# A change to a kernel

A Trainium2 kernel in raw Bass. Each change is traced through the code before it is run; then its result is given, and at the end why.

## The inputs

From the reference program:

~~~python
D_MODEL = 1024
BATCH = 1
SEQ = 256
DEPTH = 1
CHUNK = 64
Q_BLOCK = 128
SB_HEADS = 8
SB_HEAD_DIM = 64
DA_HEADS = 4
DA_HEAD_DIM = 64
SB_WIDTH = SB_HEADS * SB_HEAD_DIM
DA_WIDTH = DA_HEADS * 2 * DA_HEAD_DIM
IN_WIDTH = 3 * SB_WIDTH + 3 * DA_WIDTH
N_BRANCH = 2
ROPE_THETA = 500000.0
ROPE_DIM = DA_HEAD_DIM // 4
D_FF = ((8 * D_MODEL // 3 + 255) // 256) * 256
EPS = 1e-6
NEG_INF = -1e30
DEPTH_2 = 2
N_A = DEPTH_2 // 2
N_B = DEPTH_2 - N_A
RMS_EPS = 1e-6
FOX_HEADS = 16
FOX_HEAD_DIM = D_MODEL // FOX_HEADS
FOX_WIDTH = FOX_HEADS * FOX_HEAD_DIM
MLA_HEADS = 16
MLA_NOPE = 64
MLA_ROPE = 32
MLA_V = 64
KV_RANK = 4 * MLA_V
Q_RANK = 12 * MLA_V
ROPE_THETA_2 = 10000.0
D_FF_2 = ((8 * D_MODEL // 3 + 255) // 256) * 256
_drawn_inputs = setup_inputs
def setup_inputs(seed=0):
    out = dict(first_inputs(seed))
    for name, value in second_inputs(seed + 1).items():
        if name != "x":
            out[name + "_2"] = value
    return out
def setup_inputs(seed=0):
    import zlib
    import numpy as np
    out = dict(_drawn_inputs(seed))
    spreads = {}
    factors = {'g_q': 4.433,
     'g_k': 5.702,
     'lam_q1': 8.0,
     'lam_k2': 2.751,
     'g_sub': 4.644,
     'b_gate': 8.0,
     'g_ffn': 3.568,
     'attn_norm_2': 6.24,
     'ffn_norm_2': 3.477,
     'kv_norm_2': 8.0,
     'ckv_norm_2': 8.0,
     'cq_norm_2': 8.0,
     'final_norm_2': 2.785}
    for name, (base, spread) in spreads.items():
        noise = np.random.default_rng([zlib.crc32(name.encode()), seed]).standard_normal(out[name].shape)
        drawn = base * np.exp(spread * noise) if base else spread * noise
        out[name] = __import__('jax').numpy.asarray(drawn.astype(out[name].dtype))
    for name, factor in factors.items():
        out[name] = (out[name] * factor).astype(out[name].dtype)
    return out
~~~

## The kernel

This version passes the check below. Parts that the changes do not touch are left out, as marked.

~~~python
from contextlib import ExitStack
import numpy as np
import concourse.bass as bass
from concourse import mybir
P = 128
TOK = 256
D = 1024
NC = D // P
DFF = ((8 * D // 3 + 255) // 256) * 256
NG = DFF // 256
SLAB = 1024
SLOTS = 6
# ... lines 13 to 15 left out
HEADS = 16
# ... lines 17 to 19 left out
SB, DA, GATE, BRANCH, WOUT, FFN1 = 0, 12, 24, 40, 48, 56
FOX = FFN1 + 6 * NG
FOXO = FOX + 24
# ... lines 23 to 27 left out
UQ = UV + 2
MLAO = UQ + 12
FFN3 = MLAO + 8
# ... lines 31 to 38 left out
V_LAM = 91
V_BF = V_LAM + 256
V_WF = V_BF + 16
V_END = V_WF + 128
# ... lines 43 to 50 left out
C_MCAUSAL = 1408
C_COS = 1792
C_SIN = 2048
C_COLS = 2304
# ... lines 55 to 61 stand in the diff
    f32, f32r, i32 = mybir.dt.float32, mybir.dt.float32r, mybir.dt.int32
    ALU, ACT = mybir.AluOpType, mybir.ActivationFunctionType
    with ExitStack() as ctx:
        def sb(name, shape, dt=f32):
            return ctx.enter_context(nc.sbuf_tensor(name, shape, dt))
        def sem(name):
            return ctx.enter_context(nc.semaphore(name))
        stage = sb("stage", [P, SLOTS, SLAB])
        w_hi = sb("w_hi", [P, SLOTS, SLAB], f32r)
        w_lo = sb("w_lo", [P, SLOTS, SLAB], f32r)
        xT = sb("xT", [P, NC, TOK])
        a_hi = sb("a_hi", [P, NC, TOK], f32r)
        a_lo = sb("a_lo", [P, NC, TOK], f32r)
        arena = sb("arena", [P, 10240])
        arena_r = sb("arena_r", [P, 8192], f32r)
        vec = sb("vec", [P, V_END])
        con = sb("con", [P, C_END])
        rB = sb("rB", [P, TOK])
        rQ = sb("rQ", [P, TOK])
        rKV = sb("rKV", [P, TOK])
        r_col = sb("r_col", [P, 2])
        sq = sb("sq", [P, 2 * TOK])
        pos = sb("pos", [P, TOK], i32)
        o_raw = sb("o_raw", [P, 2, TOK])
        forget = sb("forget", [P, 96])
        sumsq = sb("sumsq", [P, TOK])
        trig = sb("trig", [P, TOK])
        soft_s = sb("soft_s", [P, 2, 384])
        soft_p = sb("soft_p", [P, 2, 384])
        soft_t = sb("soft_t", [P, 2, 384])
        tmp = sb("tmp", [P, 6, TOK])
        small = sb("small", [P, 64])
        bank = [ctx.enter_context(nc.psum_tensor(f"bank{i}", [P, 512], f32)) for i in range(8)]
        def span(t, a, n):
            return t[:, a:a + n]
# ... lines 97 to 99 left out
        sb_v = span(arena, 2048, 1024).rearrange("p (t n) -> p t n", t=2)
        da_q, da_k = chunks(arena, 3072, 4), chunks(arena, 4096, 4)
        da_v = span(arena, 5120, 1024).rearrange("p (t n) -> p t n", t=2)
        gates = chunks(arena, 6144, 16)
        fox_q, fox_k = chunks(arena, 0, 8), chunks(arena, 2048, 8)
        fox_v = span(arena, 4096, 2048).rearrange("p (t n) -> p t n", t=2)
        mla_q, mla_k = chunks(arena, 0, 16), chunks(arena, 4096, 16)
        mla_v = span(arena, 8192, 2048).rearrange("p (t n) -> p t n", t=2)
        cq, ckv = chunks(arena, 8192, 6), chunks(arena, 8192 + 1536, 2)
        k_rope = span(arena, 3840, TOK)
# ... lines 110 to 112 left out
        fo_hi, fo_lo = chunks(arena_r, 0, 8), chunks(arena_r, 2048, 8)
        pick = span(arena_r, 4096, 2048).rearrange("p (h t) -> p h t", t=P)
        decay = span(arena_r, 6144, TOK)
        cq_hi, cq_lo = chunks(arena_r, 0, 6), chunks(arena_r, 1536, 6)
# ... lines 117 to 125 stand in the diff
        lam_sum, lam_exp, neg_lam, g_sub, neg_b = (small[:, 0:2], small[:, 2:4], small[:, 4:5], small[:, 5:6],
                                                   small[:, 48:64])
        s_max, s_neg, s_sum, s_inv = small[:, 8:16], small[:, 16:24], small[:, 24:32], small[:, 32:40]
        in_x = [sem(f"in_x{i}") for i in range(4)]
        in_vec, in_con, in_pos, out_done = (sem(n) for n in ("in_vec", "in_con", "in_pos", "out_done"))
# ... lines 131 to 137 stand in the diff
            sem(n) for n in ("z_done", "z_log", "z_sp", "z_masked", "incl_done", "a_exp", "a_masked",
                             "sbo_done", "sbo_hi", "sbo_lo"))
        g_taken, g_scaled, g_ready, branch_taken = (sem(n) for n in ("g_taken", "g_scaled", "g_ready", "branch_taken"))
        pair_sq, pair_sum, pair_r, pair_n, rot_done, pair_ready = (
            sem(n) for n in ("pair_sq", "pair_sum", "pair_r", "pair_n", "rot_done", "pair_ready"))
        lam_ready, lamx_ready, lamc_ready = sem("lam_ready"), sem("lamx_ready"), sem("lamc_ready")
        ds_done, ds_taken, ds_exp, dp_ready, dt_done, dt_taken, do_done, do_taken, dms_done, dr_ready, \
            dn_ready, do_hi, do_lo = (
                sem(n) for n in ("ds_done", "ds_taken", "ds_exp", "dp_ready", "dt_done", "dt_taken", "do_done",
                                 "do_taken", "dms_done", "dr_ready", "dn_ready", "do_hi", "do_lo"))
        mix_ready, mhi_ready, mlo_ready = sem("mix_ready"), sem("mhi_ready"), sem("mlo_ready")
        acc_done = sem("acc_done")
        gu_scaled, silu_ready, ff_made, ffhi_ready, fflo_ready = (
            sem(n) for n in ("gu_scaled", "silu_ready", "ff_made", "ffhi_ready", "fflo_ready"))
        wf_ready, wfhi_ready, f_done, f_abs, f_log, f_ready, c_done, pick_ready, chi_ready, decay_ready = (
            sem(n) for n in ("wf_ready", "wfhi_ready", "f_done", "f_abs", "f_log", "f_ready", "c_done", "pick_ready",
                             "chi_ready", "decay_ready"))
        s_done, s_taken, p_exp, p_ready, t_done, t_taken, o_done, o_hi, o_lo = (
            sem(n) for n in ("s_done", "s_taken", "p_exp", "p_ready", "t_done", "t_taken", "o_done", "o_hi", "o_lo"))
        lat_raw, lathi_ready, latlo_ready, latsum_done, latr_ready, latcol_done, latcol_ready = (
            sem(n) for n in ("lat_raw", "lathi_ready", "latlo_ready", "latsum_done", "latr_ready", "latcol_done",
                             "latcol_ready"))
        uq_taken, rq_ready, uk_taken, uv_taken, rope_ready, krope_ready = (
            sem(n) for n in ("uq_taken", "rq_ready", "uk_taken", "uv_taken", "rope_ready", "krope_ready"))
        krope2_ready, fin_made = sem("krope2_ready"), sem("fin_made")
        trig_arg, trig_ready = sem("trig_arg"), sem("trig_ready")
        out_ready, pout_ready, fin_squared = sem("out_ready"), sem("pout_ready"), sem("fin_squared")
        sq_made, sq_added, sq_first = sem("sq_made"), sem("sq_added"), sem("sq_first")
        silu_scaled, trig_signed = sem("silu_scaled"), sem("trig_signed")
        pick_clear = sem("pick_clear")
        dve_step, act_step = sem("dve_step"), sem("act_step")
# ... lines 169 to 182 left out
        def gain(m, c):
            return span(vec, V_GAIN + 8 * m + c, 1)
# ... lines 185 to 202 left out
        def add_index(m):
            return 7 * m + (6 if m > 4 else 0)
# ... lines 205 to 208 left out
        def _(sp):
            for n in range(SLOTS):
                sp.dma_start(stage[:, n, :], slab_d[n]).then_inc(loaded[n], 16)
                if n == 0:
                    sp.dma_start(vec[:, :], vec_d).then_inc(in_vec, 16)
                    for i in range(4):
                        sp.dma_start(xT[:, 2 * i:2 * i + 2, :], xT_d[:, 2 * i:2 * i + 2, :]).then_inc(in_x[i], 16)
# ... lines 216 to 219 left out
            with sp.Fori(1, rounds) as i:
                for c in range(SLOTS):
                    sp.wait_ge(lo_made, i * SLOTS + (c + 1 - SLOTS))
                    sp.dma_start(stage[:, c, :], slab_d[bass.ds(i * SLOTS + c, 1)].rearrange("a p n -> p (a n)")
                                 ).then_inc(loaded[c], 16)
            for n in range(rounds * SLOTS, NSLAB):
                sp.wait_ge(lo_made, n + 1 - SLOTS)
                sp.dma_start(stage[:, n % SLOTS, :], slab_d[n]).then_inc(loaded[n % SLOTS], 16)
            for c in range(NC):
# ... lines 229 to 233 left out
            sp.wait_ge(out_done, 16 * NC)
        @block.tensor
        def _(pe):
            def mm(out, lhsT, rhs, start):
                return nc.tensor.matmul(out, lhsT, rhs, start=start, stop=True, skip_group_check=True)
            def by_weights(slot, col, out, x_hi, x_lo, start):
                hi, lo = w_hi[:, slot, col:col + P], w_lo[:, slot, col:col + P]
                mm(out, hi, x_hi, start)
                mm(out, hi, x_lo, False)
                return mm(out, lo, x_hi, False)
            def by_tokens(hi, lo, out, x_hi, x_lo, start):
                mm(out, x_hi, hi, start)
                mm(out, x_lo, hi, False)
                return mm(out, x_hi, lo, False)
            def column_slab(n, slot, out, hi=a_hi, lo=a_lo, split=None, base=0):
                pe.wait_ge(lo_made, n + 1)
                for k in range(NC):
                    if split is not None:
# ... lines 252 to 264 stand in the diff
                        pe.wait_ge(lo_made, n + j + 1)
                    last = by_weights((n + j) % SLOTS, c * P, acc(c), *xs[j], False)
                    if c == NC - 1:
                        last.then_inc(slab_done, 1)
                    if c in (1, 3, 5) and j:
                        last.then_inc(acc_done, 1)
            def norm_sum(m):
                pe.wait_ge(in_con, 16)
                pe.wait_ge(sq_added, add_index(m) + 7)
                mm(half(7, 0), ones, sumsq[:, :], True).then_inc(sum_done, 1)
            def norm_cols(source, ready, count, out, done):
                pe.wait_ge(ready, count)
                for t in range(2):
                    last = mm(out[:, t:t + 1], source[0:1, t * P:(t + 1) * P], con[0:1, C_ONES:C_ONES + 1], True)
                last.then_inc(done, 1)
            def qkv_slab(J, c, n, m):
                slot = n % SLOTS
                if c < 4:
                    if J:
                        pe.wait_ge(qk_taken, 4 * J + c - 3)
                    first = J in (0, 4) and c == 0
                    column_slab(n, slot, half(QK_BANK[c], 0), split=alo_ready if first else None,
# ... lines 287 to 289 left out
                if J and c == 4:
                    pe.wait_ge(v_taken, J)
# ... lines 292 to 298 left out
            def sb_scores(h):
                r, c, b = slice(64 * (h % 2), 64 * (h % 2) + 64), h // 2, bank[6 + h % 2]
                pe.wait_ge(qk_taken, 8)
# ... lines 302 to 304 left out
                mm(b[:, 256:384], sb_k[r, c, P:TOK], sb_q[r, c, P:TOK], False).then_inc(z_done, 1)
            def sb_between(h):
# ... lines 307 to 310 left out
                mm(b[:, 256:384], con[:, C_TRI:C_TRI + P], sp_[:, 256:384], False).then_inc(incl_done, 1)
# ... lines 312 to 314 left out
            def sb_values(h):
                c = h // 2
                pe.wait_ge(v_taken, 2)
# ... lines 318 to 322 left out
            def da_norm_sum(p):
# ... lines 324 to 326 left out
                mm(bank[0][:, :], con[:, C_PAIR:C_PAIR + P], sq[:, :], True).then_inc(pair_sum, 1)
            def da_rotate(p):
# ... lines 329 to 331 left out
                else:
                    pe.wait_ge(v_taken, 4)
                mm(bank[3][:, :], con[:, C_ROT:C_ROT + P], da_pair(p), True).then_inc(rot_done, 1)
# ... lines 335 to 347 left out
            def da_turn(h):
# ... lines 349 to 351 left out
                turn(soft_p[:, 0, :], bank[0]).then_inc(dt_done, 1)
            def da_values(h):
                pe.wait_ge(v_taken, 4)
# ... lines 355 to 360 left out
            def da_out_sum(h):
                pe.wait_ge(do_taken, h + 1)
                mm(half(1, 0), ones, sq[:, 0:TOK], True).then_inc(dms_done, 1)
            def scores(g):
                q, k, _ = soft(g)
                if g < HEADS:
                    pe.wait_ge(qk_taken, 16 + 4 * (g // 4 + 1))
                    pe.wait_ge(decay_ready, 2)
                else:
                    pe.wait_ge(uq_taken, g % HEADS + 1)
                    pe.wait_ge(uk_taken, 2)
                    pe.wait_ge(krope_ready, g % HEADS // 8 + 1)
                    pe.wait_ge(krope2_ready, g % HEADS // 8 + 1)
# ... lines 374 to 385 left out
            def turned(g):
# ... lines 387 to 389 left out
                turn(soft_p[:, g % 2, :], bank[7]).then_inc(t_done, 1)
            def outputs(g):
                h, c = g % HEADS, g // 2
                _, _, v = soft(g)
                if g < HEADS:
                    pe.wait_ge(v_taken, 4 + g // 4 + 1)
                pe.wait_ge(t_taken, g + 1)
                if g % 2 == 0 and c:
                    pe.wait_ge(o_lo, c)
                values(v, h, 64, soft_t[:, g % 2, :], half(5, 0)[64 * (g % 2):64 * (g % 2) + 64, :]
                       ).then_inc(o_done, 1)
            def attend(n):
                for at, steps in ((SB_AT, {2: sb_values, 0: sb_scores, 1: sb_between}),
                                  (DA_AT, {0: da_scores, 2: da_turn, 3: da_values, 4: da_out_sum}),
                                  (SOFT_AT, {2: outputs, 0: scores, 1: turned})):
                    for lag, step in steps.items():
                        if n - lag in at:
                            step(at[n - lag])
            def ffn_round(f, base, i, first=False, last=False):
                for p in range(2):
                    n, q = base + 6 * i + 2 * p, 22 * f + 2 * i + p
                    if not (first and f == 0):
                        pe.wait_ge(gu_scaled, q - 1)
                    column_slab(n, (base + 2 * p) % SLOTS, half(4 + 2 * p, 0),
                                split=alo_ready if first and p == 0 else None, base=8 * (2 * f + 1))
                    if not (first and f == 0):
                        pe.wait_ge(ff_made, q - 1)
                    if first and p:
                        pe.wait_ge(r_ready, 2 * f + 2)
                    column_slab(n + 1, (base + 2 * p + 1) % SLOTS, half(5 + 2 * p, 0))
                    if first and p == 0:
                        norm_sum(2 * f + 1)
                xs = [(ff_hi[:, p, :], ff_lo[:, p, :]) for p in range(2)]
                n, q = base + 6 * i + 4, 22 * f + 2 * i
                if last:
                    last_rows(n, xs, [(fflo_ready, q + 1), (fflo_ready, q + 2)])
                    return
                for p in range(2):
                    pe.wait_ge(fflo_ready, q + p + 1)
                    row_slab(n + p, (base + 4 + p) % SLOTS, *xs[p], first and p == 0)
            def ffn(f, base):
                ffn_round(f, base, 0, first=True)
# ... lines 432 to 445 stand in the diff
                    qkv_slab(J, c, n, 0)
                    if n == 3:
                        norm_sum(0)
                    if n == 4:
                        norm_cols(rB, r_ready, 1, bank[7][:, 256:258], col_done)
# ... lines 451 to 455 left out
            for c in range(16):
                n = GATE + c
                if c >= 2:
                    pe.wait_ge(g_taken, c - 1)
                else:
                    pe.wait_ge(qk_taken, 16)
                column_slab(n, n % SLOTS, half(GATE_BANK[c % 2], 0))
                if c < 4:
                    da_norm_sum(c)
                if 2 <= c < 6:
                    da_rotate(c - 2)
                attend(n)
            for s in range(8):
# ... lines 469 to 475 stand in the diff
                    pe.wait_ge(do_lo, 4)
                if s % 4 >= 2:
                    pe.wait_ge(branch_taken, s - 1)
                pe.wait_ge(lo_made, n + 1)
                hi, lo, b = (ob_hi, ob_lo, branch_bank(s)) if side else (oa_hi, oa_lo, branch_bank(s))
                for e in range(2):
                    for k in range(4):
# ... lines 483 to 489 stand in the diff
                    n = FOX + 6 * (J - 4) + c
                    qkv_slab(J, c, n, 2)
                    if n == FOX + 1:
                        norm_sum(2)
                    if n == FOX + 2:
                        norm_cols(rB, r_ready, 3, bank[7][:, 256:258], col_done)
                    if n == FOX + 3:
                        pe.wait_ge(wf_ready, 1)
                        pe.wait_ge(col_ready, 2)
# ... lines 499 to 507 stand in the diff
                        for r in (0, 64):
                            out = bank[7][r:r + 16, 256:512]
                            mm(out, forget[:, 64:80], con[:, C_TRIF:C_TRIF + TOK], True)
# ... lines 511 to 519 stand in the diff
                if i >= 4:
                    pe.wait_ge(lat_raw, i - 3)
                if i < 6:
                    column_slab(n, n % SLOTS, lat_bank(i), split=alo_ready if i == 0 else None, base=32)
                else:
                    column_slab(n, n % SLOTS, lat_bank(i), b_hi, b_lo, split=blo_ready if i == 6 else None)
                if i == 1:
                    norm_sum(4)
                if i == 6:
                    pe.wait_ge(sq_added, add_index(5) - 1)
                    mm(half(7, 0), ones, sumsq[:, :], True).then_inc(latsum_done, 1)
            pe.wait_ge(latlo_ready, 8)
            for e in range(4):
# ... lines 533 to 538 left out
                for k in range(2):
                    for c in range(4):
                        if e < 2:
                            last = by_weights(m % SLOTS, 512 * k + P * c, half(banks[c // 2], c % 2),
                                              ckv_hi[:, k, :], ckv_lo[:, k, :], k == 0 and c % 2 == 0)
                        elif c < 2:
                            w, x = slice(512 * k, 512 * k + 512), (slice(None), k, slice(c * P, c * P + P))
                            last = by_tokens(w_hi[:, m % SLOTS, w], w_lo[:, m % SLOTS, w],
                                             bank[banks[c]][:, :], ckv_hi[x], ckv_lo[x], k == 0)
                last.then_inc(slab_done, 1)
                if e == 0:
                    pe.wait_ge(sq_added, add_index(5))
                    pe.wait_ge(latr_ready, 1)
                    mm(half(7, 0), ones, sumsq[:, :], True).then_inc(latsum_done, 1)
                if e == 1:
                    norm_cols(rKV, latr_ready, 2, bank[7][:, 256:258], latcol_done)
            for s in range(12):
# ... lines 556 to 559 left out
                for j in range(8):
# ... lines 561 to 564 left out
                        pe.wait_ge(uk_taken, 2)
                    if b == 0 and h >= 4:
                        pe.wait_ge(uq_taken, h - 3)
                    last = by_weights(n % SLOTS, j * P, uq_out(h), cq_hi[:, b, :], cq_lo[:, b, :],
# ... lines 569 to 576 stand in the diff
                if c == 0:
                    pe.wait_ge(ff_made, 22 * 3)
                last = mm(half(7, 0), ones, squared[:, c, :], c == 0)
            last.then_inc(sum_done, 1)
        @block.scalar
        def _(act):
            steps = [0]
            def chain(ins):
                steps[0] += 1
                ins.then_inc(act_step, 1)
                act.wait_ge(act_step, steps[0])
            def split_hi(n, slot, turn):
                act.wait_ge(loaded[slot], 16 * (turn + 1))
                nc.scalar.activation(w_hi[:, slot, :], stage[:, slot, :], ACT.Copy).then_inc(hi_made, 1)
            def next_hi(n):
                if n + SLOTS < NSLAB:
                    act.wait_ge(slab_done, n + 1)
                    split_hi(n + SLOTS, n % SLOTS, n // SLOTS + 1)
            def inverse_rms(out, sums, count):
                chain(nc.scalar.activation(out, sums, ACT.Ln, scale=1.0 / count, bias=eps[0:out.shape[0], :]))
                return nc.scalar.activation(out, out, ACT.Exp, scale=-0.5)
            def log1p_exp(t, sign=1.0):
                chain(nc.scalar.activation(t, t, ACT.Exp, scale=sign))
# ... lines 600 to 605 left out
            def squares(m, chunks_):
                for c in chunks_:
                    if c == 0:
                        nc.scalar.activation(sumsq[:, :], xT[:, c, :], ACT.Square).then_inc(sq_first, 1)
                    else:
                        square(xT[:, c, :], add_index(m) + c - 1)
            def norm_start(m):
                for c in range(NC):
                    act.wait_ge(x_ready, 8 * (m - 1) + c + 1)
# ... lines 615 to 620 left out
            def v_out(J, v, n):
# ... lines 622 to 627 left out
                last.then_inc(v_taken, 1)
            def split_out(out, h, done, count, ready, dst):
                if h % 2:
                    act.wait_ge(done, count)
                    nc.scalar.activation(dst, out, ACT.Copy).then_inc(ready, 1)
            def latent_split(i):
                raw, g, hi, _ = latent(i)
                act.wait_ge(lat_raw, i + 1)
                nc.scalar.activation(hi, raw, ACT.Copy, scale=g).then_inc(lathi_ready, 1)
# ... lines 637 to 647 left out
            def sb_exp(h):
                act.wait_ge(incl_done, h + 1)
                nc.scalar.activation(soft_t[:, h % 2, :], bank[6 + h % 2][:, 0:384], ACT.Exp).then_inc(a_exp, 1)
# ... lines 651 to 660 left out
            def da_turned(h):
                act.wait_ge(dt_done, h + 1)
                nc.scalar.activation(soft_t[:, h % 2, :], bank[0][:, 0:384], ACT.Copy).then_inc(dt_taken, 1)
# ... lines 664 to 667 left out
            def da_out_norm(h):
                act.wait_ge(dms_done, h + 1)
                inverse_rms(tmp[:, 4, :], half(1, 0), P).then_inc(dr_ready, 1)
            def da_out(h):
                act.wait_ge(dn_ready, h + 1)
                nc.scalar.activation(ob_hi[:, h, :], tmp[:, 5, :], ACT.Copy).then_inc(do_hi, 1)
# ... lines 674 to 681 left out
            def turned(g):
                act.wait_ge(t_done, g + 1)
                nc.scalar.activation(soft_t[:, g % 2, :], bank[7][:, 0:384], ACT.Copy).then_inc(t_taken, 1)
# ... lines 685 to 694 left out
            def rows_out(base):
                for n in range(base, base + NC):
                    next_hi(n) if n < base + NC - 2 else None
                    attend(n)
                attend(base + NC)
                attend(base + NC + 1)
            def ffn_round(f, base, i, first=False, last=False):
                for c in range(6):
                    slot, n, q = (base + c) % SLOTS, base + 6 * i + c, 22 * f + 2 * i + c // 2
# ... lines 704 to 715 left out
                    if c in (1, 3):
                        act.wait_ge(ff_made, q + 1)
                        nc.scalar.activation(ff_hi[:, c // 2, :], tmp[:, 4 + c // 2, :], ACT.Copy
                                             ).then_inc(ffhi_ready, 1)
                    if not last or (c < 4 and f < 2):
                        act.wait_ge(slab_done, n + 1)
                        split_hi(n + SLOTS, slot, i + (base + c) // SLOTS + 1)
            def silu(q, p):
                nc.scalar.activation(tmp[:, 2 + p, :], tmp[:, p, :], ACT.Silu).then_inc(silu_ready, 1)
            def ffn(f, base):
                ffn_round(f, base, 0, first=True)
# ... lines 727 to 730 left out
            def after_rows(base, m):
                norm_start(m)
                for n in (base + NC - 2, base + NC - 1):
# ... lines 734 to 737 left out
            for c in range(NC):
                if c % 2 == 0:
                    act.wait_ge(in_x[c // 2], 16)
                nc.scalar.activation(a_hi[:, c, :], xT[:, c, :], ACT.Copy, scale=gain(0, c)).then_inc(ahi_ready, 1)
# ... lines 742 to 748 stand in the diff
                    norm_end(0)
                if n % 6 == 5:
                    v_out(n // 6, sb_v, n)
                next_hi(n)
# ... lines 753 to 760 left out
            def gates_out(c):
                act.wait_ge(g_scaled, c + 2)
                x = gates[:, c:c + 2, :]
                chain(log1p_exp(x, -1.0))
                nc.scalar.activation(x, x, ACT.Exp, scale=-1.0).then_inc(g_ready, 2)
            for c in range(16):
                n = GATE + c
                if 1 <= c < 5:
# ... lines 769 to 771 left out
                    inverse_rms(tmp[:, 4:6, :].rearrange("p c t -> p (c t)"), bank[0][:, :], 64
                                ).then_inc(pair_r, 1)
                if c < 4:
                    act.wait_ge(qk_taken, 12 if c < 2 else 16)
# ... lines 776 to 796 left out
            for n in range(FOX, FOXO):
# ... lines 798 to 802 left out
                if n == FOX + 4:
                    act.wait_ge(f_abs, 1)
                    log1p_exp(forget[:, 32:64]).then_inc(f_log, 1)
# ... lines 806 to 818 left out
            for i in range(9):
                n = DQ + i
                if i < 4:
                    for c in (2 * i, 2 * i + 1):
                        nc.scalar.activation(b_hi[:, c, :], xT[:, c, :], ACT.Copy, scale=gain(7, c)
                                             ).then_inc(bhi_ready, 1)
# ... lines 825 to 859 left out
            for c in range(NC):
                act.wait_ge(x_ready, 8 * 5 + c + 1)
                nc.scalar.activation(squared[:, c, :], xT[:, c, :], ACT.Square).then_inc(fin_squared, 1)
            for c in range(NC):
                nc.scalar.activation(gained[:, c, :], xT[:, c, :], ACT.Copy, scale=gain(6, c)).then_inc(fin_made, 1)
# ... lines 865 to 867 left out
        def _(dve):
            steps = [0]
            def chain(ins):
                steps[0] += 1
                ins.then_inc(dve_step, 1)
                dve.wait_ge(dve_step, steps[0])
# ... lines 874 to 877 left out
            def minus_hi(out, a, hi):
                return nc.vector.tensor_tensor(out, a, hi.bitcast(f32), ALU.subtract)
            def split_lo(n, slot):
                dve.wait_ge(hi_made, n + 1)
                minus_hi(w_lo[:, slot, :], stage[:, slot, :], w_hi[:, slot, :]).then_inc(lo_made, 1)
# ... lines 883 to 885 left out
            def scaled_lo(out, x, g, hi):
                return nc.vector.scalar_tensor_tensor(out, x, g, hi.bitcast(f32), ALU.mult, ALU.subtract)
# ... lines 888 to 892 left out
            def norm_start(m, last_slab):
                def low(c):
                    dve.wait_ge(ahi_ready, 8 * m + c + 1)
                    scaled_lo(a_lo[:, c, :], xT[:, c, :], gain(m, c), a_hi[:, c, :]).then_inc(alo_ready, 1)
                for c in range(NC):
                    if m:
                        acc_ready(m, c, last_slab)
                        nc.vector.tensor_tensor(xT[:, c, :], xT[:, c, :], acc(c), ALU.add).then_inc(x_ready, 1)
# ... lines 901 to 904 left out
            def column(m, count):
                dve.wait_ge(col_done, count)
                nc.vector.tensor_copy(r_col[:, :], bank[7][:, 256:258]).then_inc(col_ready, 1)
            def qk_out(J, c, n):
# ... lines 909 to 913 left out
                if c < 2 and J < 2:
                    nc.vector.scalar_tensor_tensor(q[:, chunk, :], src, 0.125, rB[:, :], ALU.mult, ALU.mult
                                                   ).then_inc(qk_taken, 1)
                else:
                    times((q, k)[c // 2][:, chunk, :], src, rB[:, :]).then_inc(qk_taken, 1)
            def sb_softplus(h):
                dve.wait_ge(z_log, h + 1)
                nc.vector.scalar_tensor_tensor(soft_p[:, h % 2, :], bank[6 + h % 2][:, 0:384], 0.0,
                                               soft_s[:, h % 2, :], ALU.max, ALU.add).then_inc(z_sp, 1)
            def sb_out(h):
                if h % 2:
                    dve.wait_ge(sbo_hi, h // 2 + 1)
                    minus_hi(oa_lo[:, h // 2, :], half(5, 0), oa_hi[:, h // 2, :]).then_inc(sbo_lo, 1)
# ... lines 927 to 931 left out
            def da_max(h):
# ... lines 933 to 939 left out
                nc.vector.tensor_scalar(s_neg[:, 0:4], s_max[:, 0:4], -0.125, None, ALU.mult).then_inc(ds_taken, 1)
# ... lines 941 to 959 left out
            def da_out_low(h):
                dve.wait_ge(do_hi, h + 1)
                minus_hi(ob_lo[:, h, :], tmp[:, 5, :], ob_hi[:, h, :]).then_inc(do_lo, 1)
# ... lines 963 to 980 left out
            def out_low(g):
                if g % 2:
# ... lines 983 to 985 left out
                    minus_hi(lo[:, c, :], half(5, 0), hi[:, c, :]).then_inc(o_lo, 1)
# ... lines 987 to 995 left out
            def rows_out(base):
                for n in range(base, base + NC + 2):
                    attend_first(n)
                    if n < base + NC - 2:
                        next_lo(n)
                    attend(n)
# ... lines 1002 to 1005 left out
            def ffn_round(f, base, i, first=False, last=False):
                for c in range(6):
                    n, q, p = base + 6 * i + c, 22 * f + 2 * i + c // 2, c // 2
                    if c in (0, 2):
# ... lines 1010 to 1012 left out
                        times(tmp[:, p, :], half(4 + 2 * p, 0), rB[:, :]).then_inc(gu_scaled, 1)
                    if c in (1, 3):
                        dve.wait_ge(silu_ready, q + 1)
                        times(tmp[:, p, :], tmp[:, 2 + p, :], rB[:, :]).then_inc(silu_scaled, 1)
                        dve.wait_ge(silu_scaled, q + 1)
                        dve.wait_ge(slab_done, n + 1)
                        times(tmp[:, 4 + p, :], half(5 + 2 * p, 0), tmp[:, p, :]).then_inc(ff_made, 1)
                    if c == 3 and (first or last):
                        dve.wait_ge(ffhi_ready, q + 1)
                        minus_hi(ff_lo[:, p, :], tmp[:, 4 + p, :], ff_hi[:, p, :]).then_inc(fflo_ready, 1)
                    if not last or c < (4 if f < 2 else LAG):
                        split_lo(n + SLOTS - LAG, (base + c - LAG) % SLOTS)
                    if c == 1 or (c == 3 and not (first or last)):
                        dve.wait_ge(ffhi_ready, q + 1)
                        minus_hi(ff_lo[:, p, :], tmp[:, 4 + p, :], ff_hi[:, p, :]).then_inc(fflo_ready, 1)
            def ffn(f, base):
                ffn_round(f, base, 0, first=True)
# ... lines 1030 to 1038 left out
            for n in range(1, SLOTS - LAG):
                split_lo(n, n)
            for e in range(2):
                q, k = (span(vec, V_LAM + 128 * e + 64 * i, 64) for i in range(2))
                last = nc.vector.tensor_tensor_reduce(out=forget[:, 0:64] if e else tmp[:, 0, 0:64], in0=q, in1=k, scale=1.0,
                                                      scalar=0.0, op0=ALU.mult, op1=ALU.add,
                                                      accum_out=lam_sum[:, e:e + 1])
            last.then_inc(lam_ready, 1)
            nc.vector.tensor_scalar(g_sub, span(vec, V_GSUB, 1), 1.0 - LAMBDA_INIT, None, ALU.mult)
            for n in range(DA):
                if n == 2:
                    for c in range(4):
                        qk_out(0, c, c)
                next_lo(n)
                if n == 3:
                    column(0, 1)
# ... lines 1055 to 1061 stand in the diff
                    dve.wait_ge(lamx_ready, 1)
                    chain(nc.vector.tensor_tensor(neg_lam, lam_exp[:, 1:2], lam_exp[:, 0:1], ALU.subtract))
                    chain(nc.vector.tensor_scalar(neg_lam, neg_lam, -LAMBDA_INIT, None, ALU.add))
                next_lo(n)
# ... lines 1066 to 1068 left out
            def normed_pair(p):
                x = da_pair(p)
                dve.wait_ge(pair_r, p + 1)
                nc.vector.scalar_tensor_tensor(x, x, span(vec, V_GQ + p % 2, 1),
                                               tmp[:, 4:6, :].rearrange("p c t -> p (c t)"), ALU.mult, ALU.mult
                                               ).then_inc(pair_n, 1)
            def rotated_pair(p):
                x, r = da_pair(p), tmp[:, 0:2, :]
                dve.wait_ge(rot_done, p + 1)
                for i in range(2):
                    t = slice(i * TOK, (i + 1) * TOK)
                    times(r[:, i, :], half(3, i), con[:, C_SIN:C_SIN + TOK])
                    last = times(x[:, t], x[:, t], con[:, C_COS:C_COS + TOK])
                chain(last)
                nc.vector.tensor_tensor(x, x, r.rearrange("p c t -> p (c t)"), ALU.add).then_inc(pair_ready, 1)
            for c in range(16):
# ... lines 1085 to 1092 left out
                times(gates[:, c, :], half(GATE_BANK[c % 2], 0), rB[:, :]).then_inc(g_taken, 1)
                dve.wait_ge(g_taken, c + 1)
# ... lines 1095 to 1097 left out
            def mix_low(j):
                dve.wait_ge(mhi_ready, j + 1)
                minus_hi(b_lo[:, 2 * j:2 * j + 2, :], gates[:, 2 * j:2 * j + 2, :], b_hi[:, 2 * j:2 * j + 2, :]
                         ).then_inc(mlo_ready, 1)
# ... lines 1102 to 1121 left out
            chain(nc.vector.tensor_copy(arg, pos[r, :]))
            chain(nc.vector.tensor_scalar(ang, arg, con[r, C_COLS + 1:C_COLS + 2], None, ALU.mult))
            chain(nc.vector.tensor_scalar(turns, ang, 0.15915494309189535, 12582912.0, ALU.mult, ALU.add))
            chain(nc.vector.tensor_scalar(turns, turns, -12582912.0, None, ALU.add))
            for part in TWO_PI:
                chain(nc.vector.scalar_tensor_tensor(ang, turns, -part, ang, ALU.mult, ALU.add))
            chain(nc.vector.tensor_scalar(arg, ang, 3.1415925, -3.1415925, ALU.min, ALU.max))
            chain(minus_abs(arg[0:32, :], ang[0:32, :]))
            nc.vector.tensor_scalar(arg[0:32, :], arg[0:32, :], 1.5707964, None, ALU.add).then_inc(trig_arg, 1)
            rows_out(WOUT)
            after_rows(WOUT, 1)
            ffn(0, FFN1)
            for n in range(FOX, FOXO):
                attend_first(n)
                J, c = 4 + (n - FOX) // 6, (n - FOX) % 6
                if n == FOX + 1:
                    dve.wait_ge(trig_ready, 1)
                    nc.vector.tensor_scalar(trig[r, :], trig[r, :], con[r, C_COLS + 2:C_COLS + 3], None, ALU.mult
                                            ).then_inc(trig_signed, 1)
                if n == FOX + 2:
                    qk_out(4, 0, FOX)
                    qk_out(4, 1, FOX + 1)
                    column(2, 2)
                next_lo(n)
                if n >= FOX + 2 and c < 4:
                    qk_out(J, c, n)
# ... lines 1148 to 1158 stand in the diff
                                                   ALU.min, ALU.subtract).then_inc(f_ready, 1)
                if n == FOX + 5:
                    dve.wait_ge(chi_ready, 1)
                    for a in (0, 64):
                        minus_hi(decay[a + 32:a + 48, :], bank[7][a:a + 16, 256:512], decay[a:a + 16, :]
                                 ).then_inc(decay_ready, 1)
                attend(n)
            rows_out(FOXO)
            after_rows(FOXO, 3)
            ffn(1, FFN2)
            for i in range(9):
# ... lines 1170 to 1179 stand in the diff
                    if j < 8:
                        raw, g, hi, lo = latent(j)
                        times(raw, lat_bank(j), rB[:, :]).then_inc(lat_raw, 1)
                        if j:
                            next_lo(n)
                        dve.wait_ge(lathi_ready, j + 1)
                        scaled_lo(lo, raw, g, hi).then_inc(latlo_ready, 1)
                    else:
                        b = lat_bank(8)
                        times(k_rope[64:96, :], b[64:96, :], trig[64:96, :])
                        chain(times(tmp[64:96, 0, :], b[96:128, :], trig[96:128, :]))
                        chain(nc.vector.tensor_tensor(k_rope[64:96, :], k_rope[64:96, :], tmp[64:96, 0, :], ALU.add))
# ... lines 1192 to 1197 left out
            for e in range(4):
# ... lines 1199 to 1201 left out
                if e in (1, 2):
                    dve.wait_ge(slab_done, UK + e)
                    for c in (0, 2):
                        src = bank[kv_banks(e - 1)[c // 2]]
# ... lines 1206 to 1211 left out
                if e == 1:
                    dve.wait_ge(latcol_done, 1)
                    nc.vector.tensor_copy(r_col[:, :], bank[7][:, 256:258]).then_inc(latcol_ready, 1)
            for s in range(12):
# ... lines 1216 to 1220 left out
                for h in range(8 * s // 6, 8 * (s + 1) // 6):
                    if h == HEADS - 1:
                        dve.wait_ge(krope_ready, 2)
                        dve.wait_ge(krope2_ready, 2)
                    times(mla_q[:, h, :], uq_out(h), rQ[:, :]).then_inc(uq_taken, 1)
# ... lines 1226 to 1228 left out
            rows_out(MLAO)
            after_rows(MLAO, 5)
            ffn(2, FFN3)
            dve.wait_ge(r_ready, 7)
            for c in range(NC):
# ... lines 1234 to 1238 left out
        def _(pool):
            def below(t):
                t = t.rearrange("p (b t) -> p b t", b=3)[:, 0:3:2, :]
                return nc.gpsimd.affine_select(out=t, in_=t, compare_op=ALU.is_gt, fill=0.0, base=0,
                                               pattern=[[0, 2], [1, P]], channel_multiplier=-1)
            def add_squares(start, count, first):
# ... lines 1245 to 1254 stand in the diff
                    pool.wait_ge(z_sp, h + 1)
                    below(soft_p[:, h % 2, :]).then_inc(z_masked, 1)
                    pool.wait_ge(a_exp, h + 1)
                    below(soft_t[:, h % 2, :]).then_inc(a_masked, 1)
            for m in range(1, 5):
                add_squares(add_index(m), 7, m + 1)
                if m == 1:
                    pool.wait_ge(slab_done, WOUT + NC)
                    nc.gpsimd.memset(decay[:, :].bitcast(f32), 0.0)
                    nc.gpsimd.memset(pick[:, :, :].bitcast(f32), 0.0).then_inc(pick_clear, 1)
                    pool.wait_ge(pick_clear, 1)
                    for a in range(0, P, 32):
                        nc.gpsimd.tensor_copy(
# ... lines 1268 to 1274 stand in the diff
            for i in range(2):
                nc.gpsimd.tensor_copy(mla_k[64:96, 8 * i:8 * i + 8, :], half_heads(k_rope[64:96, :])
                                      ).then_inc(krope_ready, 1)
                pool.wait_ge(krope_ready, i + 1)
            add_squares(add_index(5), 7, 8)
            pool.wait_ge(r_ready, 7)
            for c in POOL_CHUNKS:
                pool.wait_ge(fin_made, c + 1)
                nc.gpsimd.tensor_tensor(outT[:, c, :], gained[:, c, :], rB[:, :], ALU.mult).then_inc(pout_ready, 1)
# ... lines 1284 to 1355 left out
def _vectors(a):
# ... lines 1357 to 1362 left out
    wf = a["fox_w_in_2"][0][:, 3072:].reshape(NC, P, 16).transpose(1, 0, 2).reshape(P, 128)
# ... lines 1364 to 1386 left out
~~~

## The check

Each version is built for the chip and then run in the instruction-level simulator with its race detector on. The run must end, and the outputs must be finite and agree with the reference within bounds. A version can fail by a data race, a semaphore race, a deadlock, NaN or inf, wrong values, a read of memory that it has not written, or a refusal by the build. The simulator fills memory that was never written with NaN and refuses most reads of bytes that still belong to an earlier tile.

## Change 1, to the kernel above

~~~diff
--- before.py
+++ after.py
@@ -55,7 +55,7 @@
 C_END = 2307
 SB_AT = {DA + h: h for h in range(8)}
 DA_AT = {GATE + n: h for h, n in enumerate((6, 9, 11, 13))}
-FOX_AT = {FOX + 6 * (j + 1) + i: 4 * j + i for j in range(4) for i in range(4)}
+FOX_AT = {FOX + 6 * j + (4 if j else 6) + i: 4 * j + i for j in range(4) for i in range(4)}
 MLA_AT = {UQ + 1 + h: HEADS + h for h in range(HEADS)}
 SOFT_AT = {**FOX_AT, **MLA_AT}
 def trunk(nc, xT_d, slab_d, vec_d, con_d, pos_d, out_d):
@@ -117,9 +117,9 @@
         ckv_hi, ckv_lo = chunks(arena_r, 3072, 2), chunks(arena_r, 3584, 2)
         b_hi, b_lo = chunks(arena_r, 4096, 8), chunks(arena_r, 6144, 8)
         mo_hi, mo_lo = b_hi, b_lo
-        wf = span(vec, V_WF, 128)
-        wf_hi = sb("wf_hi", [P, 128], f32r)
-        wf_lo = sb("wf_lo", [P, 128], f32r)
+        wf = span(vec, V_WF, 128).rearrange("p (k h) -> p k h", h=HEADS)
+        wf_split = sb("wf_split", [P, NC, 32], f32r)
+        wf_hi, wf_lo = wf_split[:, :, 0:16], wf_split[:, :, 16:32]
         ident = span(con, C_ID, P)
         ones = span(con, C_ONES, P)
         eps = span(con, C_COLS, 1)
@@ -131,7 +131,7 @@
         loaded = [sem(f"loaded{i}") for i in range(SLOTS)]
         hi_made, lo_made, slab_done = sem("hi_made"), sem("lo_made"), sem("slab_done")
         x_ready, ahi_ready, alo_ready = sem("x_ready"), sem("ahi_ready"), sem("alo_ready")
-        bhi_ready, blo_ready = sem("bhi_ready"), sem("blo_ready")
+        bhi_ready, b_scaled, blo_ready = sem("bhi_ready"), sem("b_scaled"), sem("blo_ready")
         sum_done, r_ready, col_done, col_ready = sem("sum_done"), sem("r_ready"), sem("col_done"), sem("col_ready")
         qk_taken, v_taken = sem("qk_taken"), sem("v_taken")
         z_done, z_log, z_sp, z_masked, incl_done, a_exp, a_masked, sbo_done, sbo_hi, sbo_lo = (
@@ -252,13 +252,16 @@
                         pe.wait_ge(split, base + k + 1)
                     last = by_weights(slot, k * P, out, hi[:, k, :], lo[:, k, :], k == 0)
                 last.then_inc(slab_done, 1)
-            def row_slab(n, slot, x_hi, x_lo, first):
+            def row_slab(n, slot, x_hi, x_lo, first, free={}):
                 pe.wait_ge(lo_made, n + 1)
                 for c in range(NC):
+                    if c in free:
+                        pe.wait_ge(*free[c])
                     last = by_weights(slot, c * P, acc(c), x_hi, x_lo, first and c % 2 == 0)
                 last.then_inc(slab_done, 1)
-            def last_rows(n, xs, ready):
-                steps = [(c, j) for j in range(2) for c in range(4)] + [(c, j) for c in range(4, NC) for j in range(2)]
+            def last_rows(n, xs, ready, head=4):
+                steps = [(c, j) for j in range(2) for c in range(head)]
+                steps += [(c, j) for c in range(head, NC) for j in range(2)]
                 for c, j in steps:
                     if c == 0:
                         pe.wait_ge(*ready[j])
@@ -432,14 +435,15 @@
                 with pe.Fori(1, NG - 1) as i:
                     ffn_round(f, base, i)
                 ffn_round(f, base, NG - 1, last=True)
-            def rows_out(base, xs, ready):
+            def rows_out(base, xs, ready, free={}, head=4):
                 for c in range(NC - 2):
                     pe.wait_ge(*ready(c))
-                    row_slab(base + c, (base + c) % SLOTS, *xs(c), c == 0)
+                    row_slab(base + c, (base + c) % SLOTS, *xs(c), c == 0, {} if c else free)
                     attend(base + c)
                 for n in range(base + NC - 2, base + NC + 2):
                     attend(n)
-                last_rows(base + NC - 2, [xs(NC - 2), xs(NC - 1)], [ready(NC - 2), ready(NC - 1)])
+                last_rows(base + NC - 2, [xs(NC - 2), xs(NC - 1)], [ready(NC - 2), ready(NC - 1)],
+                          head)
             for J in range(2):
                 for c in range(6):
                     n = SB + 6 * J + c
@@ -469,7 +473,7 @@
                 n, (j, side) = BRANCH + s, branch(s)
                 if s == 0:
                     pe.wait_ge(sbo_lo, 4)
-                    pe.wait_ge(g_taken, 16)
+                    pe.wait_ge(g_taken, 15)
                 if s == 1:
                     pe.wait_ge(ds_taken, 4)
                 if s == 4:
@@ -483,7 +487,7 @@
                         last = by_weights(n % SLOTS, k * TOK + e * P, half(b, e), hi[:, k, :], lo[:, k, :], k == 0)
                 last.then_inc(slab_done, 1)
                 attend(n)
-            rows_out(WOUT, lambda c: (b_hi[:, c, :], b_lo[:, c, :]), lambda c: (mlo_ready, c // 2 + 1))
+            rows_out(WOUT, lambda c: (b_hi[:, c, :], b_lo[:, c, :]), lambda c: (mlo_ready, c // 2 + 1), head=2)
             ffn(0, FFN1)
             for J in range(4, 8):
                 for c in range(6):
@@ -499,9 +503,9 @@
                         for k in range(NC):
                             for t in range(2):
                                 x = (slice(None), k, slice(t * P, t * P + P))
-                                w = slice(16 * k, 16 * k + 16)
-                                last = by_tokens(wf_hi[:, w], wf_lo[:, w], bank[7][:, 16 * t:16 * t + 16],
-                                                 a_hi[x], a_lo[x], k == 0 and t == 0)
+                                out = bank[7][:, 32 * t:32 * t + 32]
+                                mm(out, a_hi[x], wf_split[:, k, :], k == 0 and t == 0)
+                                last = mm(out, a_lo[x], wf_split[:, k, :], False)
                         last.then_inc(f_done, 1)
                     if n == FOX + 5:
                         pe.wait_ge(f_ready, 1)
@@ -511,9 +515,8 @@
                             last = mm(out[:, P:TOK], forget[:, 80:96], con[:, C_TRIF:C_TRIF + P], False)
                         last.then_inc(c_done, 1)
                     attend(n)
-            pe.wait_ge(qk_taken, 32)
-            pe.wait_ge(v_taken, 8)
-            rows_out(FOXO, lambda c: (fo_hi[:, c, :], fo_lo[:, c, :]), lambda c: (o_lo, c + 1))
+            rows_out(FOXO, lambda c: (fo_hi[:, c, :], fo_lo[:, c, :]), lambda c: (o_lo, c + 1),
+                     free={0: (qk_taken, 32), 6: (v_taken, 8)})
             ffn(1, FFN2)
             for i in range(9):
                 n = DQ + i
@@ -569,8 +572,8 @@
                                       b == 0)
                 last.then_inc(slab_done, 1)
                 attend(n)
-            pe.wait_ge(uq_taken, HEADS)
-            rows_out(MLAO, lambda c: (mo_hi[:, c, :], mo_lo[:, c, :]), lambda c: (o_lo, 8 + c + 1))
+            rows_out(MLAO, lambda c: (mo_hi[:, c, :], mo_lo[:, c, :]), lambda c: (o_lo, 8 + c + 1),
+                     free={0: (uq_taken, 14), 2: (uq_taken, 15), 4: (uq_taken, 16)})
             ffn(2, FFN3)
             for c in range(NC):
                 pe.wait_ge(fin_squared, c + 1)
@@ -742,7 +745,7 @@
             for n, cs in ((1, (0, 1)), (2, (2, 3, 4)), (3, (5, 6, 7)), (4, ()), (5, ())):
                 split_hi(n, n, 0)
                 squares(0, cs)
-            nc.scalar.activation(wf_hi[:, :], wf, ACT.Copy).then_inc(wfhi_ready, 1)
+            nc.scalar.activation(wf_hi, wf, ACT.Copy).then_inc(wfhi_ready, 1)
             for n in range(DA):
                 if n == 0:
                     act.wait_ge(in_con, 16)
@@ -1055,7 +1058,7 @@
                 if n >= 6 and n % 6 < 4:
                     qk_out(n // 6, n % 6, n)
             dve.wait_ge(wfhi_ready, 1)
-            minus_hi(wf_lo[:, :], wf, wf_hi[:, :]).then_inc(wf_ready, 1)
+            minus_hi(wf_lo, wf, wf_hi).then_inc(wf_ready, 1)
             for n in range(DA, GATE):
                 attend_first(n)
                 if n == DA:
@@ -1148,11 +1151,13 @@
                 if n == FOX + 4:
                     dve.wait_ge(f_done, 1)
                     dve.wait_ge(col_ready, 2)
-                    for t in range(2):
-                        last = nc.vector.scalar_tensor_tensor(
-                            forget[:, 16 * t:16 * t + 16], bank[7][:, 16 * t:16 * t + 16], r_col[:, t:t + 1],
-                            span(vec, V_BF, 16), ALU.mult, ALU.add)
-                    chain(last)
+                    for part in range(2):
+                        for t in range(2):
+                            out = forget[:, 16 * t:16 * t + 16]
+                            last = nc.vector.scalar_tensor_tensor(
+                                out, bank[7][:, 32 * t + 16 * part:32 * t + 16 * part + 16], r_col[:, t:t + 1],
+                                out if part else span(vec, V_BF, 16), ALU.mult, ALU.add)
+                        chain(last)
                     minus_abs(forget[:, 32:64], forget[:, 0:32]).then_inc(f_abs, 1)
                     dve.wait_ge(f_log, 1)
                     nc.vector.scalar_tensor_tensor(forget[:, 64:96], forget[:, 0:32], 0.0, forget[:, 32:64],
@@ -1170,10 +1175,6 @@
                 n = DQ + i
                 if i in (0, 8):
                     next_lo(n)
-                if 1 <= i < 5:
-                    for c in (2 * i - 2, 2 * i - 1):
-                        dve.wait_ge(bhi_ready, c + 1)
-                        scaled_lo(b_lo[:, c, :], xT[:, c, :], gain(7, c), b_hi[:, c, :]).then_inc(blo_ready, 1)
                 for j in {0: (), 1: (0, 1)}.get(i, (i,)):
                     dve.wait_ge(slab_done, DQ + j + 1)
                     dve.wait_ge(r_ready, 5)
@@ -1245,10 +1246,20 @@
                 pool.wait_ge(sq_first, first)
                 for i in range(start, start + count):
                     pool.wait_ge(sq_made, i + 1)
-                    if i > start:
+                    if i:
                         pool.wait_ge(sq_added, i)
                     nc.gpsimd.tensor_tensor(sumsq[:, :], sumsq[:, :], sq[:, (i % 2) * TOK:(i % 2 + 1) * TOK],
                                             ALU.add).then_inc(sq_added, 1)
+            def kv_low(c):
+                pool.wait_ge(x_ready, 8 * 3 + c + 1)
+                if c == 0:
+                    pool.wait_ge(fflo_ready, 22 * 2)
+                nc.gpsimd.tensor_scalar(tmp[:, 5, :], xT[:, c, :], gain(7, c), None, ALU.mult).then_inc(b_scaled, 1)
+                pool.wait_ge(b_scaled, c + 1)
+                pool.wait_ge(bhi_ready, c + 1)
+                nc.gpsimd.tensor_tensor(b_lo[:, c, :], tmp[:, 5, :], b_hi[:, c, :].bitcast(f32), ALU.subtract
+                                        ).then_inc(blo_ready, 1)
+                pool.wait_ge(blo_ready, c + 1)
             add_squares(0, 7, 1)
             for h in range(9):
                 if h < 8:
@@ -1268,7 +1279,11 @@
                             pick[a:a + 16, :, :], ident[a:a + 16, a:a + 16].unsqueeze(2).to_broadcast([16, 16, P])
                         ).then_inc(pick_ready, 1)
                         pool.wait_ge(pick_ready, a // 32 + 1)
-            add_squares(add_index(5) - 6, 5, 6)
+            for c in range(3):
+                kv_low(c)
+            for i in range(5):
+                add_squares(add_index(5) - 6 + i, 1, 6)
+                kv_low(3 + i)
             add_squares(add_index(5) - 1, 1, 7)
             pool.wait_ge(rope_ready, 1)
             pool.wait_ge(sq_added, add_index(5))
~~~

### Trace

1. The diff, hunk by hunk.
- `FOX_AT`: heads 0-3 stay at FOX+6..9, and heads 4j+i (j≥1) move to FOX+6j+4+i. It touches banks 5, 6 and 7, `qk_taken`, `v_taken` and `o_lo`.
- `wf` becomes [P,8,16]. `wf_split` [P,8,32] f32r replaces two [P,128] tensors, the same bytes.
- New semaphore `b_scaled`.
- `row_slab` gains `free` waits; `last_rows` and `rows_out` gain `head`.
- Branch `s == 0`: `g_taken` 16 becomes 15.
- WOUT uses `head=2`.
- The forget matmuls write `bank[7][:, 0:64]`.
- FOXO and MLAO: the waits before `rows_out` move to chunks of the first slab.
- The ACT and DVE splits of `wf` use strided views; DVE sums two parts into `forget`.
- DVE's `b_lo` block is removed; Pool's `kv_low` writes `tmp[:, 5, :]` and `b_lo`.
- `add_squares`: `if i > start` becomes `if i`.

2. `FOX_AT` by hand. The keys are FOX+6..9 (g 0-3), +10..13 (g 4-7), +16..19 (g 8-11) and +22..25 (g 12-15): sixteen distinct keys. Can `scores(g)` block PE on a later slab? `scores(4)` runs in `attend(FOX+10)` and needs `qk_taken` ≥ 24. That count comes from J=5, c=3, slab FOX+9, which is already issued. DVE issues `qk_out(J, c, n)` at n=FOX+9. `scores(12)` at FOX+22 needs 32, from slab FOX+21. `outputs(4)` has lag 2, so it runs at FOX+12 and needs `v_taken` ≥ 6, from slab FOX+11. `outputs(12)` runs at FOX+24 = FOXO, after slab FOX+23 feeds count 8. Every wait points backwards in PE's stream.

3. Does `rows_out(FOXO)` wait on outputs behind it? `ready(c)` is `(o_lo, c+1)`. c=5 needs head 11, output at FOX+21. `last_rows` needs 7 and 8, from heads 13 and 15 at FOXO+1 and FOXO+3. All precede their waits. Do earlier heads overwrite live data? `fo_hi`/`fo_lo` span `arena_r` 0:4096, while `pick` and `decay` start at 4096 and 6144. Head 4's `outputs` waits `(o_lo, 2)` before reusing `half(5, 0)`. The ACT and DVE `attend` bodies are left out.

4. Forget matmuls. `out` is 32 fp32 columns: t=0 at 0:32, t=1 at 32:64, one bank. `start` is set only at k=0, t=0. The Trainium skill, "PSUM — Partial Sum Buffer", states that such a matmul clears the written-bits of the whole bank, and that later groups on disjoint columns overwrite first, then add. So t=1 overwrites at k=0 and accumulates afterwards. Columns 0:16 hold (a_hi+a_lo)·wf_hi and 16:32 hold (a_hi+a_lo)·wf_lo. Earlier bank 7 contents: `norm_sum(2)` in `half(7, 0)` was consumed before `norm_cols` passed `r_ready` 3, and columns 256:258 are released by `pe.wait_ge(col_ready, 2)`.

5. DVE's sum. Part 0 writes `forget[:, 0:16]` and `[16:32]` as psum·`r_col` + bias. `chain(last)` waits on the t=1 instruction. Part 1 reads `out` and adds the lo columns·`r_col`. The same page calls VectorE's queue strict FIFO. The t=0 write has one intervening instruction and the wait before its reread. One tensor input comes from PSUM, which is legal. The sum is (hi+lo)·r + b. `wf_split` is written by ACT (`wfhi_ready`), then DVE (`wf_ready`), and PE waits `wf_ready` 1. Host column 16k+h matches `"p (k h) -> p k h"`.

6. `g_taken` 15. Gate 15 sits in `half(GATE_BANK[1], 0)` and may still be read by DVE when slab BRANCH+0 writes `branch_bank(0)`. Count 15 frees `GATE_BANK[0]` only. `branch_bank`, `GATE_BANK` and `da_max` are left out, so a conflict with s=0 or s=1 is neither shown nor excluded.

7. `head=2`. The steps are (0,0),(1,0),(0,1),(1,1), then (c,0),(c,1) for c=2..7. The `c == 0` waits still precede the first use of each j. `acc_done` fires at (1,1),(3,1),(5,1): three increments in the old order. After (1,1) no step touches acc 0 or 1. `slab_done` fires at (7,0),(7,1) as before.

8. `free` waits. FOXO's first slab writes `acc(0)` after `qk_taken` 32, and `acc(6)` after `v_taken` 8. `ffn_round` uses banks 4-7 for gate/up, which points to `acc(c)` lying in banks 0-3, two chunks each, so chunk 6 opens bank 3. Whether `v_out` reads only that bank, and whether `uq_out(13..15)` match chunks 0, 2 and 4, rests on lines left out. The counts are reachable: 32, 8, 16.

9. The removed DVE block carried only `bhi_ready` waits and eight `blo_ready` increments. `kv_low` supplies eight, in order c=0..7, and PE waits `base + k + 1` = 1..8. Operands are all SBUF, which GpSimd can reach. `b_lo` (6144:8192) overlaps `decay`. Its last PE reader, `scores(15)`, precedes FFN2, and `x_ready` 25 follows FFN2's accumulation. `xT[:, c]` is written by DVE with `x_ready` 24+c+1; the next write follows PE's `MLAO` matmuls into `acc(c)`, after PE consumed `blo_ready` 8.

10. `tmp[:, 5, :]`. The last earlier users, in `ffn_round`: DVE writes it, ACT reads it (`ffhi_ready`), DVE reads it (`fflo_ready`). FFN2's last q is 22+20+1=43, so 44 = `22 * 2` covers the last read. Between trips, `pool.wait_ge(blo_ready, c + 1)` closes the reuse, and `b_scaled` orders the write before the subtract. The next printed writer is FFN3, behind `blo_ready` 8. DVE's rope code prints only `tmp[64:96, 0, :]`; parts of lines 1192-1228 are left out.

11. Pool order against deadlock. `add_index(4)`=28 gives i=28..34, and `add_index(5)`=41 gives i=35..39, then 40. `kv_low(0..2)` follow `add_squares(28, 7, 5)`. They need `bhi_ready` 1..3, made by ACT at i=0,1 after `norm_start`. `add_squares(35)` needs `sq_first` 6, after `lat_raw` 1 from slab DQ, which needs nothing from `kv_low`. `kv_low(4..7)` need ACT's i=2,3. A `square` with index k can need at most `sq_added` k−1. Index 37 needs add 35, behind `kv_low(0..2)`. Index 38 needs add 36, behind `kv_low(3)` (`bhi_ready` 4, i=1). Index 39 needs add 37, behind `kv_low(4)` (i=2). A cycle needs square 39 placed before ACT's i=2, yet it depends on latent 5. PE's slab DQ+6 needs `blo_ready` 8, hence add 39, hence latent 5's slab DQ+5, already issued. No cycle forms.

12. `if i`. With count-1 calls each add to `sumsq` needs the previous add complete; `pool.wait_ge(sq_added, i)` provides it. At a group start, i equals the adds already issued (7, 14, …, 35, 40, 41), so the wait is satisfiable.

13. Weighing. No step produced a fault certain on any schedule. The possible ones are PSUM conflicts from the loosened `g_taken` and `free` waits, whose bank maps are unprinted. The riskiest new printed access is Pool's write to `tmp[:, 5, :]`, closed by `pool.wait_ge(fflo_ready, 22 * 2)` and `pool.wait_ge(blo_ready, c + 1)`. The forecast is a pass, with a data race the likeliest alternative.

Verdict before the run: it passes the check (chance of passing: 66 in 100).

### Result

The version passed the check.

## Why change 1 passed

A near version deadlocked:

~~~text
DeadlockException: Deadlock detected!
simulate(): machine quiescent with 42 timeline(s) still parked — deadlock:
  core 0 I-4128: parked on SemWait { wait: SyncWait { sync_type: semaphore, id: 122, ant_name: Some("blo_ready"), wait_mode: sem_ge_imm, wait_value: Some(1), wait_reg: None }, receive_overhead_ns: 29 }
  core 0 I-4150: parked on Device
~~~

From that version to this one:

~~~diff
--- before.py
+++ after.py
@@ -1252,5 +1252,5 @@
                                             ALU.add).then_inc(sq_added, 1)
             def kv_low(c):
-                pool.wait_ge(x_ready, 32 + c + 1)
+                pool.wait_ge(x_ready, 8 * 3 + c + 1)
                 if c == 0:
                     pool.wait_ge(fflo_ready, 22 * 2)
~~~

The fragile place is Pool's new `kv_low`, now the only printed source of `blo_ready`. PE needs that semaphore at slab `DQ + 6` through `split=blo_ready if i == 6`. The rule comes from the code: `x_ready` rises by eight per residual add, and ScalarE's `norm_start(m)` waits for `8 * (m - 1) + c + 1`. So m=4, the add after FFN2, gives counts 25 to 32. m=5, from `after_rows(MLAO, 5)`, gives 33 to 40.

`pool.wait_ge(x_ready, 8 * 3 + c + 1)` asks for 25 to 32. Those counts come before the `DQ` slabs and mark the `xT` that ScalarE splits into `b_hi`.

The near version waited for `32 + c + 1`, which is 33 at c=0. That count needs the `MLAO` slabs, which PE issues only after passing `blo_ready`, while `blo_ready` 1 needs `kv_low(0)`. The message shows the cycle's end: `I-4128` parked on `blo_ready` with value 1, likely PE's `pe.wait_ge(split, base + k + 1)` at k=0. By the counts, a chip would hang the same way (not run).

The reuse of `tmp[:, 5, :]` is closed by `pool.wait_ge(fflo_ready, 22 * 2)` and `pool.wait_ge(blo_ready, c + 1)`.

The trace in hindsight. Steps 9 and 11 decided it: step 9 tied `kv_low` to `x_ready` 25 to 32 after FFN2, and step 11 found no cycle through Pool's order. Steps 3, 6, 8, 10 and 11 rested on left-out lines. Step 8 inferred the banks of `acc(c)`. Step 11 assumed where ScalarE's `square` calls stand, what they wait for, and that `sq_first` 6 follows `lat_raw` 1. The result settles, for the simulator only, the doubts on `g_taken` 15, the `free` waits, later writers of `tmp[:, 5, :]` and the Pool order.

To carry over. When a step moves to another engine and gets a new wait on a running counter such as `x_ready`, list which phase makes each range of counts. Then check that the chosen range is produced before the consumer's own wait on the moved step.
